# A change to a kernel

A Trainium2 kernel in raw Bass. Each change is traced through the code before it is run; then its result is given, and at the end why.

## The inputs

From the reference program:

~~~python
D_MODEL = 1024
BATCH = 1
SEQ = 512
DEPTH = 1
CTX_LEN = 256
GRID_W = 64
D_SSD = 1024
SSD_HEAD_DIM = 64
SSD_HEADS = D_SSD // SSD_HEAD_DIM
SSD_GROUPS = 4
SSD_HPG = SSD_HEADS // SSD_GROUPS
SSD_STATE = 128
SSD_CONV = 5
SSD_CHUNK = 128
D_CONV = 1024
SC_WIDTH = 3
D_MIX = D_SSD + D_CONV
XBC_DIM = D_SSD + 2 * SSD_GROUPS * SSD_STATE
IN_COLS = D_SSD + XBC_DIM + 2 * SSD_HEADS + 3 * D_CONV
PEER_HEADS = 8
PEER_N_KEYS = 128
PEER_N_EXPERTS = PEER_N_KEYS * PEER_N_KEYS
PEER_TOPK = 16
PEER_QUERY_DIM = 256
PEER_HALF = PEER_QUERY_DIM // 2
PEER_BLOCK = 128
N_MOD = 6
EPS = 1e-6
kernel_name = "hymba_ssd_shortconv_peer_prefix_block"
_drawn_inputs = setup_inputs
def setup_inputs(seed: int = 0) -> dict:
    key = jax.random.key(seed)
    ks = jax.random.split(key, 24)
    nrm = lambda k, shape, s: jax.random.normal(k, shape, jnp.float32) * s
    gain = lambda k, n: 1.0 + nrm(k, (DEPTH, n), 0.05)
    u = jax.random.uniform(ks[10], (DEPTH, 2, SSD_HEADS), jnp.float32)
    dt0 = jnp.exp(u * (np.log(0.1) - np.log(0.001)) + np.log(0.001)).astype(jnp.float32)
    dt_bias = dt0 + jnp.log(-jnp.expm1(-dt0))
    a_log = jnp.log(jax.random.uniform(ks[11], (DEPTH, 2, SSD_HEADS), jnp.float32, 1.0, 16.0))
    return {
        'x': nrm(ks[0], (BATCH, SEQ, D_MODEL), 1.0),
        'c': nrm(ks[1], (BATCH, D_MODEL), 1.0),
        'ctx': nrm(ks[2], (BATCH, CTX_LEN, D_MODEL), 1.0),
        'c_ctx': nrm(ks[3], (D_MODEL,), 1.0),
        'w_ada': nrm(ks[4], (DEPTH, D_MODEL, N_MOD * D_MODEL), 0.5 * D_MODEL ** -0.5),
        'b_ada': nrm(ks[5], (DEPTH, N_MOD * D_MODEL), 0.02),
        'g_pre_mix': gain(ks[6], D_MODEL),
        'g_post_mix': gain(ks[7], D_MODEL),
        'g_pre_ffn': gain(ks[8], D_MODEL),
        'g_post_ffn': gain(ks[9], D_MODEL),
        'w_in': nrm(ks[12], (DEPTH, D_MODEL, IN_COLS), D_MODEL ** -0.5),
        'ssd_conv_w': nrm(ks[13], (DEPTH, SSD_CONV, XBC_DIM), SSD_CONV ** -0.5),
        'ssd_conv_b': nrm(ks[14], (DEPTH, XBC_DIM), 0.02),
        'ssd_dt_bias': dt_bias,
        'ssd_a_log': a_log,
        'ssd_d': 1.0 + nrm(ks[15], (DEPTH, SSD_HEADS), 0.1),
        'ssd_norm_g': gain(ks[16], D_SSD),
        'sc_conv_w': nrm(ks[17], (DEPTH, SC_WIDTH, D_CONV), SC_WIDTH ** -0.5),
        'sc_norm_g': gain(ks[18], D_CONV),
        'w_out': nrm(ks[19], (DEPTH, D_MIX, D_MODEL), D_MIX ** -0.5),
        'peer_w_q': nrm(ks[20], (DEPTH, D_MODEL, PEER_HEADS * PEER_QUERY_DIM), D_MODEL ** -0.5),
        'peer_keys': nrm(ks[21], (DEPTH, PEER_HEADS, 2, PEER_N_KEYS, PEER_HALF), PEER_HALF ** -0.5),
        'peer_u': nrm(ks[22], (DEPTH, PEER_N_EXPERTS, D_MODEL), D_MODEL ** -0.5),
        'peer_v': nrm(ks[23], (DEPTH, PEER_N_EXPERTS, D_MODEL), D_MODEL ** -0.5),
    }
def setup_inputs(seed=0):
    import zlib
    import numpy as np
    out = dict(_drawn_inputs(seed))
    spreads = {}
    factors = {'g_post_ffn': 3.797}
    for name, (base, spread) in spreads.items():
        noise = np.random.default_rng([zlib.crc32(name.encode()), seed]).standard_normal(out[name].shape)
        drawn = base * np.exp(spread * noise) if base else spread * noise
        out[name] = __import__('jax').numpy.asarray(drawn.astype(out[name].dtype))
    for name, factor in factors.items():
        out[name] = (out[name] * factor).astype(out[name].dtype)
    return out
~~~

## The kernel

This version passes the check below. Parts that the changes do not touch are left out, as marked.

~~~python
from collections import deque
from contextlib import ExitStack
import concourse.bass as bass
from concourse import mybir
F32 = mybir.dt.float32
U32 = mybir.dt.uint32
ALU = mybir.AluOpType
ACT = mybir.ActivationFunctionType
AX = mybir.AxisListType.X
P = 128
EPS = 1e-6
KB = 256
# ... lines 13 to 17 left out
def build(nc, x, x_t, ctx_in, ctx_t, rows_a, rows_b, w_ada, w_in, w_dt, conv_w, dt_bias, a_log, d_skip, w_out, w_q, keys,
          uv_tab, out):
    SEQ, D = x.shape[1], x.shape[2]
    CTX = ctx_in.shape[1]
    KD = D // P
    LT, CT = SEQ // P, CTX // P
    NT = LT + CT
    HEADS = dt_bias.shape[2]
    XBC = conv_w.shape[2]
    NXB = XBC // P
    NX = D // P
    NG = (NXB - NX) // 2
    HPG = HEADS // NG
    HD = D // HEADS
    GW = HPG * HD
    NCTX = NX + NG
    NQ, NKEYS = keys.shape[1], keys.shape[2]
    PH = NQ // 2
    NE = PH * TOP
    WCOL = 256
    T_XBC = D // WCOL
    T_GB = T_XBC + XBC // WCOL
    T_GC, T_V = T_GB + D // WCOL, T_GB + 2 * D // WCOL
    WRING = 4
    NA = LT // 2
    HS = NA * P
    halves = (range(NA), range(NA, LT))
    SETUP = ["rowsA", ("ada1", 0), "rowsB", ("ada1", 1), ("ada1T", 0), "rb", ("ada1", 2), ("ada1T", 1), "rbc",
             ("ada1", 3), ("ada1T", 2), ("ada1T", 3)]
    plan = []
    for step in SETUP:
        plan.append(step)
    for ct in range(NXB):
        plan.append(("xl", ct))
        if ct < NCTX:
            plan.append(("xc", ct))
    plan += ["dtl", "dtc", ("z", 0, 0), "dt", "ada2"]
    plan += [("z", hq, 0) for hq in range(1, 4)]
    plan += [("xsT", m, h) for m in range(NT) for h in range(2)] + [("bT", m) for m in range(NT)]
    plan += ["acsT", "acs", "m2T"]
    fwd = [("f", m) for m in range(LT, NT)] + [("f", m) for m in range(LT - 1)]
    bwd = [("b", m) for m in reversed(range(LT, NT))] + [("b", m) for m in reversed(range(1, LT))]
    steps = [s for pair in zip(fwd, bwd) for s in pair]
    projs = [(kind, ct) for ct in range(NX) for kind in ("gc", "v", "gb")]
    NXST = 3
    SCHED = [("x", k) for k in range(NXST)]
    n_proj = 0
    def add_proj():
        nonlocal n_proj
        if n_proj < len(projs):
            SCHED.append(("proj", n_proj))
            n_proj += 1
    for k in range(len(steps)):
        if k % 2 == 0:
            add_proj()
# ... lines 73 to 85 stand in the diff
            if m == LT - 1 and g == 1:
                SCHED.append(("gn", 0))
# ... lines 88 to 94 stand in the diff
        if m + 1 < LT:
            SCHED += [("cb", m + 1), ("r", (m + 1, 0))]
        else:
            SCHED.append(("yT", 0))
        SCHED.append(("off", m))
        add_proj()
        SCHED.append(("out", (m, 0)))
    SCHED.append(("out", (LT - 1, 1)))
    while n_proj < len(projs):
        add_proj()
    for kind, n in SCHED:
        if kind == "proj":
            plan.append((*projs[n], 0))
        elif kind == "step":
            plan += [("st", n, 0), ("st", n, 1)]
        elif kind == "cb":
            plan.append(("cb", n))
        elif kind == "y" and n[1] % 2 == 0:
            plan.append(("y", n[0], n[1] // 2))
        elif kind == "yT":
            plan += [("yT", n, h) for h in range(2)]
        elif kind == "off":
            plan += [(nm, n, h) for nm in ("of", "ob") for h in range(2)]
    plan += [("wa", 0, 0, 1), ("wa", 0, 0, 0), ("ss", 0), ("wa", 0, 1, 1), ("wa", 0, 1, 0)]
    plan += [("yT", 1, h) for h in range(2)] + [("wa", 1, 0, 1)]
    place = {name: (n % NBANK, n // NBANK) for n, name in enumerate(plan)}
    assert len(place) == len(plan)
    NPK = LT * NE
    NBT = NPK // 2
    BT = NE // 2
    BP = TOP
    QB = NQ // 4
    units = [(2 * tp + i, 2 * qh + k) for tp in range(2) for qh in range(QB // 2) for i in range(2) for k in range(2)]
    assert len(set(units)) == LT * QB
    NUA = len(units) // 2
    groups = [(0, 0, (0,)), (0, 0, (1,))]
    groups += [(n // QB, n % QB, (0, 1)) for n in range(1, LT * QB)]
    def unit_steps(u):
        return [("q", *u, 0), ("q", *u, 1), ("qT", *u), ("s", *u)]
    pe_side, act_side, dve_side = ([[] for _ in range(NBT)] for _ in range(3))
    ready = {}
    def query_unit(u, p, gap=2):
        ready[u] = p + 2 * gap + 3
        for item, n in zip(unit_steps(u), (p, p + 1, p + 1 + gap, p + 1 + 2 * gap)):
            pe_side[n].append(item)
            act_side[n + 1].append(item)
    dve_side[1].append(("wad", 1, 1))
    act_side[2].append(("n1", 1))
    for n in range(2):
        dve_side[3 + n].append(("n2", 1, n))
        dve_side[6 + n].append(("n4", 1, n))
    act_side[5].append(("n3", 1))
    pe_side[8].append(("h2T", 1))
    act_side[9].append(("h2T", 1))
    for u, p, gap in zip(units[1:NUA], (0, 9, 11, 13, 17, 20, 23), (1, 1, 1, 1, 2, 2, 2)):
# ... lines 150 to 165 left out
    for n, (kind, ct) in enumerate(projs):
        product(8 + n, ("proj", n))
# ... lines 168 to 170 left out
        elif kind == "gb":
# ... lines 172 to 197 left out
    for i, (kind, m) in enumerate((kind, m) for kind in ("n2", "n4") for m in halves[1]):
# ... lines 199 to 269 left out
    for name, b in ((("wa", 1, 0, 0), 6), (("wa", 1, 1, 1), 7), (("wa", 1, 1, 0), 6)):
        place[name] = (b, used[b])
        used[b] += 1
    qring = []
    for step in PE_SEQ:
        if step[0] == "h2T":
            qring += [("h2T", step[1], h) for h in range(2)]
        elif step[0] == "q" and step[3] == 0:
            qring.append(step[:3])
        elif step[0] in ("qT", "s", "q0", "qT0", "s0", "lr"):
            qring.append(step)
        elif step[0] == "z" and step[2] == 0:
            qring.append(("z", step[1], 1))
        elif step[0] == "proj":
            qring.append((*projs[step[1]], 1))
        elif step[0] == "yT":
            qring += [("yT", step[1], h) for h in range(2)]
        elif step[0] == "ss":
            qring.append(("ss", 1))
        elif step[0] == "wo" and step[3] == 0:
            qring.append((*step[:3], 1))
    for n, name in enumerate(qring):
        place[name] = (n % 4, used[n % 4] + n // 4)
    for t in range(LT):
        for h in range(2):
            b = 4 + 2 * (t % 2) + h
            place["vs", t, h] = (b, used[b] + t // 2)
    with ExitStack() as stack:
        def sb(name, shape, dt=F32):
            return stack.enter_context(nc.sbuf_tensor(name, shape, dt))
        def sem(name):
            return stack.enter_context(nc.semaphore(name))
        arena = sb("arena", [P, 196 * KB])
        def at(kib, *dims):
            n = 1
            for d in dims:
                n *= d
            lo = int(kib * KB)
            v = arena[:, lo:lo + n]
            if len(dims) == 1:
                return v
            names = "abcd"[:len(dims)]
            return v.rearrange(f"p ({' '.join(names)}) -> p {' '.join(names)}", **dict(zip(names, dims)))
        wring = at(0, WRING, KD, WCOL)
        hTl, hTc = at(32, 2, KD, HS), at(48, KD, CTX)
        xbl = at(56, NXB, SEQ)
        xbc_c = at(88, NCTX, CTX)
        zs = at(104, NA, D)
        yB = at(136, NA, D)
        scT = [at(112, NX, HS), at(120, NX, HS)]
        xin = at(164, NT, D)
        junk = at(56, NT, D)
        Bt = at(120, NT, NG * P)
        xs = at(164, NT, D)
        hf = at(56, LT, D)
# ... lines 325 to 331 stand in the diff
        rdiag = at(148, NT, P)
        wada = at(104, 2, KD, WCOL)
        asum = at(152, 2, 2 * WCOL)
        NBLK = P // 32
        apart, fold = at(157, 4 * KD * NBLK), at(157.5, P)
        xst = [at(k, D) for k in (188, 192, 96)]
        mdec = [at(k, HPG * P) for k in (52, 54, 98)]
        NMD = len(mdec)
        yT_A, yT_B = [at(164, NX, P), at(160, NX, P)], at(40, NX, HS)
        wod = [at(k, KD, WCOL) for k in (56, 64, 72, 80)]
        mod2r, acsr = at(134, P), at(138, 2, P)
        x1 = [at(k, NA, D) for k in (32, 144)]
        mixes = [at(144, NA, D), yB]
        h2s = [at(128, NA, D), at(40, NA, D)]
        mix, h2 = ([v[m // NA][:, m % NA] for m in range(LT)] for v in (mixes, h2s))
        x1t = [x1[m // NA][:, m % NA] for m in range(LT)]
        sBt = at(176, 2, 512)
        ROW_GT1, ROW_GT2, ROW_SC2, ROW_SH2 = range(4)
        rows = [at(k, D) for k in (180, 184, 188, 192)]
        all_rows = at(180, 4 * D)
        row_scratch = nc.dram_tensor("row_scratch", (4 * KD, P), F32).ap()
        acs_scratch = nc.dram_tensor("acs_scratch", (2, LT * HEADS, P), F32).ap()
        wqs = [wring[:, n] for n in range(WRING)]
        kTt = at(48, NQ, P)
        h2T = at(120, NA, KD, P)
        scur = [[at(k + 2 * q4, 4, NKEYS) for q4 in range(QB)] for k in (104, 112, 136, 112)]
        qt, qTt = at(152, 2, 512), at(156, 2, 4, P)
        gslot = [at(k, 2 * D) for k in (88, 96, 56, 64, 72, 80, 188, 152, 104, 128, 32, 0, 8)]
        NGS = len(gslot)
        late_rows = at(188, 2 * D)
        vbuf, vacc = at(160, D), at(164, D)
        onehot = at(168, 4, TOP, TOP)
        NDG = 4
        ident, ones = sb("ident", [P, P]), sb("ones", [P, P])
        early = sb("early", [P, 4, P])
        upper, lower, colA, colB = (early[:, n] for n in range(4))
        rowA, rowB = at(132, P), at(133, P)
        A_CW, A_CB, A_NG, A_SG, A_C = 0, 80, 96, 104, 112
        B_SW, B_GPM, B_GQM, B_GPF, B_GQF, B_BA = 0, 24, 32, 40, 48, 56
        nB = 104
        cs = sb("cs", [P, 2, KD])
        mod1 = sb("mod1", [P, 2 * KD, 2])
        mod2 = sb("mod2", [P, 4 * KD])
        ssum, rstd = sb("ssum", [P, NT]), sb("rstd", [P, NT])
        wdt = sb("wdt", [P, KD, 2 * HEADS])
        dtb, alog, drow = sb("dtb", [P, 2 * HEADS]), sb("alog", [P, 2 * HEADS]), sb("drow", [P, HEADS])
        SM = [P, 2, NT, HEADS]
        NSM = 2 * NT * HEADS
        smalls = sb("smalls", [P, 6 * NSM])
        adec, acs, dts, eacs, edec, wst = (
            smalls[:, n * NSM:(n + 1) * NSM].rearrange("p (d m h) -> p d m h", d=2, m=NT) for n in range(6))
        dtx, dta, dte, dtu, dtl, tot = (at(132 + n, 2, NT, HEADS) for n in range(6))
        gss, grs = sb("gss", [P, LT * NG]), sb("grs", [P, LT * NG])
        scss, mss, mrs = sb("scss", [P, LT]), sb("mss", [P, LT]), sb("mrs", [P, LT])
# ... lines 386 to 389 left out
        cbm = [at(k, NG, P) for k in (128, 130)]
        cbd, skip = at(135, NG), at(135.25, 2, HEADS)
        cbi = at(132, NG, P)
# ... lines 393 to 416 left out
        s_cbm, s_ln = sem("cb_products_copied"), sem("steps_logged")
# ... lines 418 to 430 left out
        s_xst = sem("xst_ready")
        s_sq, s_sqa = sem("sc_squared"), sem("sc_squares_added")
        s_m, s_mu, s_y = sem("mdec_ready"), sem("mdec_used"), sem("y_ready")
# ... lines 434 to 448 left out
        s_rowst, s_rowb, s_scA = sem("modulation_rows_stored"), sem("modulation_rows_spread"), sem("sc_scaled")
# ... lines 450 to 472 left out
        def await_filled(eng, name):
            b, n = place[name]
            eng.wait_ge(full[b], n + 1)
        def await_bank(eng, name):
            await_filled(eng, name)
# ... lines 478 to 529 left out
        def _(sp):
            sp.dma_start(rowA, rows_a).then_inc(s_rows, 16)
            for n, (w, j) in enumerate(loads):
                if n == wq_0[0]:
                    await_filled(sp, ("ob", LT - 1, 1))
# ... lines 535 to 539 left out
                if n == wq_0[1]:
                    await_filled(sp, ("ss", 1))
# ... lines 542 to 549 left out
                if n >= WRING:
# ... lines 551 to 553 left out
                    elif user == "wo_first":
                        sp.wait_ge(s_wofirst, 1)
                    else:
                        await_filled(sp, user)
# ... lines 558 to 568 left out
        def _(pool):
# ... lines 570 to 584 left out
            await_filled(pool, ("ada1", 3))
# ... lines 586 to 621 left out
            for kind, n in SCHED:
                if kind == "r":
                    n_r += 1
                    if waiting and n_r >= waiting[0][1] + 3:
                        squares(waiting.pop(0)[0])
                elif kind == "proj" and projs[n][0] == "gb":
# ... lines 628 to 630 left out
            await_filled(pool, ("gb", NX - 1, 0))
            pool.dma_start(x1[0], x[0, 0:HS].rearrange("(m p) d -> p m d", p=P)).then_inc(s_x1, 16)
            await_filled(pool, ("ob", LT - 1, 1))
            pool.dma_start(kTt[:].rearrange("p a b -> p (a b)"), keys.rearrange("d a n -> d (a n)")).then_inc(s_keys, 16)
            for n in range(NPK):
# ... lines 636 to 641 left out
                elif n in (3, 5):
                    await_filled(pool, ("wa", 1, 1, 1 if n == 3 else 0))
                slot = slot_of[n]
                if n in slot_comes:
                    if slot == S_ROWS:
                        pool.wait_ge(s_h2, NA if n // NE < 1 else LT)
                    elif slot == S_QT:
                        await_filled(pool, ("s", *units[NUA - 1]))
                    elif slot == S_SCUR:
                        pool.wait_ge(s_cv, QB + 1)
                    elif slot == S_H2:
                        pool.wait_ge(s_fin, NA)
                    elif slot == S_X1:
                        pool.wait_ge(s_out[0], 16 * NA)
                    else:
                        await_filled(pool, ("q", LT - 1, 2))
# ... lines 658 to 663 left out
        def _(pe):
# ... lines 665 to 693 left out
            for step in SETUP[1:]:
# ... lines 695 to 697 left out
                elif step == "rb":
                    spread("rb", 0, LT)
                elif step == "rbc":
                    spread("rbc", LT, NT)
                elif step[0] == "ada1":
# ... lines 703 to 705 left out
            def project_T(name, w, j, hT):
# ... lines 707 to 709 left out
                for k in range(KD):
                    if name == ("xl", 0):
                        pe.wait_ge(s_hmod[k % 2], k // 2 + 1)
                    elif name == ("xc", 0):
# ... lines 714 to 763 left out
            for m in range(NT):
                src, lo = (xbl, m * P) if m < LT else (xbc_c, (m - LT) * P)
                ps = claim(("bT", m))
                for g in range(NG):
# ... lines 768 to 784 left out
            def proj(n, half=0):
                name = (*projs[n], half)
                project_T(name, weights(proj_load[name]), name[1] % 2, lambda k: hTl[:, half, k, :])
            def step(k):
                d, m = steps[k]
                pe.wait_ge(s_xst, k + 1)
                for h in range(2):
                    ps = claim(("st", k, h))
# ... lines 793 to 796 left out
                    filled(last, ("st", k, h))
            def c_times_b(m):
                ps = claim(("cb", m))
                for g in range(NG):
                    last = mm(ps[:, g * P:(g + 1) * P], xbl[:, NX + g, m * P:(m + 1) * P],
                              xbl[:, NX + NG + g, m * P:(m + 1) * P], start=True, stop=True)
                filled(last, ("cb", m))
            def diagonal(mg):
                m, g = mg
                b = m * NG + g
                name = ("y", m, g // 2)
                yps = claim(name) if g % 2 == 0 else bank_of(name)
                pe.wait_ge(s_m, b + 1)
                for r in range(HPG):
                    h = g * HPG + r
# ... lines 812 to 818 left out
            def entering(m):
                await_read(pe, ("st", len(steps) - 1, 1))
                for nm, hs in (("of", hf), ("ob", hb)):
                    for h in range(2):
                        ps = claim((nm, m, h))
                        for g in range(2):
                            gg = 2 * h + g
                            last = mm(ps[:, g * GW:(g + 1) * GW], xbl[:, NX + NG + gg, m * P:(m + 1) * P],
# ... lines 827 to 836 left out
            parts = {"proj": proj, "step": step, "cb": c_times_b, "y": diagonal, "off": entering,
                     "yT": y_transpose}
            for kind, n in SCHED:
                if kind in parts:
                    parts[kind](n)
# ... lines 842 to 850 left out
            def wo_early(m, np, part, i):
# ... lines 852 to 872 left out
                elif m and np:
                    last.then_inc(s_wou, 1)
                elif m and part:
# ... lines 876 to 962 left out
            def add_row(n):
# ... lines 964 to 976 left out
                else:
                    filled(last, ("vs", t, 1))
                    await_filled(pe, ("vs", t, 1))
# ... lines 980 to 984 left out
            def spread_row(i):
                if i == 0:
                    pe.wait_ge(s_rowb, 32)
                ps = claim(("lr", i))
                filled(mm(ps[:, :], ones[0:1, :], late_rows[0:1, i * 512:(i + 1) * 512], start=True, stop=True), ("lr", i))
            parts = {"lr": spread_row, "h2T": queries_T, "q": query_half, "qT": query_T, "s": scores, "pk": add_rows,
                     "q0": first_query, "qT0": first_query_T, "s0": first_scores, "wa": wo_early,
                     "z": lambda hq, i: z_part(hq, 1, i), "proj": lambda n: proj(n, 1), "yT": y_transpose,
                     "ss": lambda: sum_squares(1), "wo": lambda nq, part, i: wo_part(nq, part, i, 1)}
            for kind, *n in PE_SEQ:
                if kind in parts:
                    parts[kind](*n)
        @block.scalar
        def _(act):
# ... lines 999 to 1001 left out
            act.dma_start(dtb[:], dt_bias.rearrange("a d h -> a (d h)").partition_broadcast(P)[:, 0]).then_inc(s_vec, 16)
            act.dma_start(alog[:], a_log.rearrange("a d h -> a (d h)").partition_broadcast(P)[:, 0]).then_inc(s_vec, 16)
            act.dma_start(drow[:], d_skip.partition_broadcast(P)[:, 0]).then_inc(s_vec, 16)
# ... lines 1005 to 1065 left out
            act.dma_start(row_scratch, mod2r[0:4 * KD]).then_inc(s_rowst, 16)
# ... lines 1067 to 1070 left out
            def load_rows(b):
                act.dma_start(drows[b % NDR], acs_scratch.rearrange("d (b r) t -> d b (r t)", r=HPG)[:, b]
                              .partition_broadcast(P)).then_inc(s_drow[b % NDR], 16)
# ... lines 1074 to 1076 left out
            def group_squares(m):
# ... lines 1078 to 1083 left out
                for g in range(NG):
                    k = m * NG + g
                    A(dst[:, g * GW:(g + 1) * GW], src[:, g * GW:(g + 1) * GW], ACT.Square,
                      accum_out=gss[:, k:k + 1]).then_inc(s_gss, 1)
            def group_root(half):
                act.wait_ge(s_gss, (half + 1) * NA * NG)
                cols = slice(half * NA * NG, (half + 1) * NA * NG)
                A(grs[:, cols], gss[:, cols], ACT.Sqrt, bias=epsc[:, 0:1], scale=1.0 / GW).then_inc(s_groot, 1)
            def sc_root(half):
                await_read(act, ("ss", half))
                A(scss[:, half * NA:(half + 1) * NA], scss[:, half * NA:(half + 1) * NA], ACT.Sqrt, bias=epsc[:, 0:1],
                  scale=1.0 / D).then_inc(s_scr, 1)
            def gate_copy(ct, half):
                ps = await_bank(act, ("gc", ct, half))
                if ct >= 2:
                    await_read(act, ("v", ct - 2, half))
                release(A(gcs[half][:, ct % 2], ps[:, 0:HS], ACT.Copy), ("gc", ct, half))
            def y_drain(m):
                ps = await_bank(act, ("yT", m, 0))
                for k in range(4):
                    last = A(yT_tile(m, k), ps[:, k * P:(k + 1) * P], ACT.Copy,
                             scale=colA[:, A_NG + k:A_NG + k + 1])
                release(last, ("yT", m, 0))
            def sc_scale(ct):
                act.wait_ge(s_sqa, ct + 1)
                A(scT[0][:, ct], scT[0][:, ct], ACT.Copy, scale=colA[:, A_SG + ct:A_SG + ct + 1]).then_inc(s_scA, 1)
            def log_decays(b):
                m, g = b // NG, b % NG
                act.wait_ge(s_drow[b % NDR], 16 * (b // NDR + 1))
                if b == 0:
                    act.wait_ge(s_neg, 1)
                for d in range(2):
                    for r in range(HPG):
                        row = drows[b % NDR][:, d, r * P:(r + 1) * P]
                        A(row, row, ACT.Identity, bias=adec[:, d, m, g * HPG + r:g * HPG + r + 1]).then_inc(s_ldec, 1)
            def first_state(k):
                hs, dst = (hf, 1) if steps[k][0] == "f" else (hb, 2)
                for h in range(2):
                    ps = await_bank(act, ("st", k, h))
                    release(A(hs[:, dst, h * 512:(h + 1) * 512], ps[:, :], ACT.Copy), ("st", k, h))
            for kind, n in SCHED:
                if kind == "step" and n < 2:
                    first_state(n)
                    if n == 1:
                        log_decays(0)
                elif kind == "proj" and projs[n][0] == "gc":
                    ct = projs[n][1]
                    gate_copy(ct, 0)
                    if ct >= 2:
                        sc_scale(ct - 2)
                elif kind == "yT":
                    y_drain(n)
                elif kind == "cb":
                    ps = await_bank(act, ("cb", n))
                    if n >= 2:
                        act.wait_ge(s_m, (n - 1) * NG)
                    ins = A(cbm[n % 2].rearrange("p g l -> p (g l)"), ps[:, :], ACT.Copy)
                    release(ins, ("cb", n))
                    await_read(act, ("cb", n))
                    act.sem_inc(s_cbm, 1)
                elif kind == "r":
                    m, g = n
                    b = m * NG + g
                    act.wait_ge(s_ldsel, b + 1)
# ... lines 1148 to 1154 stand in the diff
                    if b + 1 < LT * NG:
                        log_decays(b + 1)
                    if g == NG - 1 and 1 <= m <= NA:
                        group_squares(m - 1)
                    if n == (NA, NG - 1):
                        group_root(0)
                    if n == (LT - 1, NG - 1):
                        act.wait_ge(s_rowst, 16)
                        act.dma_start(all_rows, row_scratch.rearrange("(a r) p -> a (r p)", a=1)
                                      .partition_broadcast(P)[:, 0]).then_inc(s_rowb, 16)
            for ct in range(NX - 2, NX):
                sc_scale(ct)
            sc_root(0)
            def sc_drain(nq, half):
                ps = await_bank(act, ("wo", nq, 1, half))
                if nq >= 2:
                    await_read(act, ("wo", nq - 2, 0, half))
                for i, m in enumerate(halves[half]):
                    last = A(sBt[:, nq % 2, i * WCOL:(i + 1) * WCOL], ps[:, i * WCOL:(i + 1) * WCOL], ACT.Copy,
                             scale=scss[:, m:m + 1])
                release(last, ("wo", nq, 1, half))
            def sc_early(m, np):
                ps = await_bank(act, ("wa", m, np, 1))
                if m:
                    await_read(act, ("wa", m - 1, np, 0))
                release(A(sBt[:, np], ps[:, :], ACT.Copy, scale=scss[:, m:m + 1]), ("wa", m, np, 1))
            def tiles(m):
                return (m, m + 1) if m < NA else (NA, LT)
            def mix_root(m):
                a, b = tiles(m)
                act.wait_ge(s_mss, b)
                A(mrs[:, a:b], mss[:, a:b], ACT.Sqrt, bias=epsc[:, 0:1], scale=1.0 / D).then_inc(s_mr, 1)
            def x1_squares(m):
                act.wait_ge(s_x1n, m + 1)
                A(mix[m], x1t[m], ACT.Square, accum_out=xss[:, m:m + 1]).then_inc(s_xss, 1)
            def x1_root(m):
                a, b = tiles(m)
                act.wait_ge(s_xss, b)
                A(xrs[:, a:b], xss[:, a:b], ACT.Sqrt, bias=epsc[:, 0:1], scale=1.0 / D).then_inc(s_xr, 1)
            def mix_squares(m):
                if m < NA:
                    for np in range(2):
                        await_read(act, ("wa", m, np, 0))
                else:
                    await_read(act, ("wo", 3, 0, 1))
                if m > 1:
                    act.wait_ge(s_mss, m)
                A(vbuf if m else vacc, mix[m], ACT.Square, accum_out=mss[:, m:m + 1]).then_inc(s_mss, 1)
                if m != NA:
                    mix_root(m)
            def x1_norm(m):
                x1_squares(m)
                if m != NA:
                    x1_root(m)
            act.wait_ge(s_scn, 1)
            for np in range(2):
                sc_early(0, np)
            mix_squares(0)
            y_drain(1)
            x1_norm(0)
            sc_early(1, 0)
            def late_modulation():
                row_done(act, last_before[S_ROWS])
                act.dma_start(late_rows[0:1], row_scratch[2 * KD:4 * KD].rearrange("(a r) p -> a (r p)", a=1)
                              ).then_inc(s_rowb, 16)
            def late_row(i):
                ps = await_bank(act, ("lr", i))
# ... lines 1222 to 1227 left out
            def query_half(m, q4, i):
                if i:
                    u = units.index((m, q4))
                    ps = await_bank(act, ("q", m, q4))
                    if u >= 2:
                        await_filled(act, unit_name("qT", u - 2))
# ... lines 1234 to 1236 left out
            def query_T(m, q4):
                u = units.index((m, q4))
                ps = await_bank(act, ("qT", m, q4))
                if u >= 2:
                    await_filled(act, unit_name("s", u - 2))
# ... lines 1242 to 1317 left out
            def late_proj(n):
# ... lines 1319 to 1331 left out
            parts = {"rows": late_modulation, "lr": late_row, "h2T": queries_T, "q": query_half, "qT": query_T, "s": scores, "rank": gates,
                     "pk": pick, "vs": products, "fin": finish, "z": late_z, "gs": group_squares,
                     "gr": lambda: group_root(1), "proj": late_proj, "sq": late_squares, "yT": y_drain,
                     "sr": lambda: sc_root(1), "wo": late_wo, "n1": mix_squares, "n3": x1_norm,
                     "q0": first_query, "qT0": first_query_T, "s0": first_scores, "wad": sc_early}
            for kind, *n in ACT_SEQ:
                if kind in parts:
                    parts[kind](*n)
        @block.vector
        def _(dve):
# ... lines 1342 to 1481 left out
            post(V.tensor_copy(acs[:].rearrange(flat), ps[:, 0:2 * NSC]))
            read_link(V.tensor_copy(tot.rearrange(flat), ps[:, 2 * NSC:4 * NSC]), "acs")
            link(V.tensor_tensor(wst[:], tot, acs[:], ALU.subtract))
            V.sem_inc(s_acs, 1)
            dve.wait_ge(s_edec, 3)
            link(V.tensor_tensor(wst[:], wst[:], dts[:], ALU.mult))
            await_read(dve, ("xsT", NT - 1, 1))
            await_read(dve, ("xsT", NT - 1, 0))
            def heads(ap):
                return ap.rearrange("p (h d) -> p h d", d=HD)
            def per_head(ap, n=HEADS):
                return ap.unsqueeze(2).to_broadcast([P, n, HD])
            def scaled_x(k):
                d, m = steps[k]
                if k >= NXST:
                    await_filled(dve, ("st", k - NXST, 1))
                V.tensor_tensor(heads(xst[k % NXST]), heads(xs[:, m]), per_head(wst[:, int(d == "b"), m, :]),
                                ALU.mult).then_inc(s_xst, 1)
            def step(k):
                d, m = steps[k]
                di = int(d == "b")
                hs = hf if d == "f" else hb
                order = [s[1] for s in steps if s[0] == d]
                i = order.index(m)
                slots = [1, 0, 1, 2, 3] if d == "f" else [2, 3, 2, 1, 0]
                dst = slots[i]
                if i == 0:
                    return
                for h in range(2):
                    if i == 1:
                        await_read(dve, ("st", k - 2, h))
                    ps = await_bank(dve, ("st", k, h))
                    cols = slice(h * 512, (h + 1) * 512)
                    src = slots[i - 1]
                    link(V.tensor_tensor(heads(hs[:, dst, cols]), heads(hs[:, src, cols]),
                                         per_head(edec[:, di, m, 8 * h:8 * h + 8], 8), ALU.mult))
                    read_link(V.tensor_tensor(hs[:, dst, cols], hs[:, dst, cols], ps[:, :], ALU.add),
                              ("st", k, h))
            wcol = lambda ct, k: colB[:, B_SW + k * NX + ct:B_SW + k * NX + ct + 1]
            def conv(ct, half):
                b = ct % 2
                d, s = rows_of(cv[half][:, b], GRID), rows_of(gcv[half][:, b], GRID)
                await_read(dve, ("gc", ct, half))
                ps = await_bank(dve, ("v", ct, half))
                read_link(V.tensor_tensor(gcv[half][:, b], gcs[half][:, b], ps[:, 0:HS], ALU.mult), ("v", ct, half))
                link(V.tensor_scalar(d, s, wcol(ct, 1), None, ALU.mult))
                link(tap(d, s, 0, SC_K, wcol(ct, 0)))
                link(tap(d, s, 2, SC_K, wcol(ct, 2)))
            def gated(ct, half):
                ps = await_bank(dve, ("gb", ct, half))
                release(V.tensor_tensor(scT[half][:, ct], cv[half][:, ct % 2], ps[:, 0:HS], ALU.mult),
                        ("gb", ct, half))
            def proj(n):
                kind, ct = projs[n]
                if kind == "v":
# ... lines 1537 to 1544 stand in the diff
                link(V.tensor_tensor(s, dts[:, 0, m, :].rearrange("p (g r) -> p g r", r=HPG),
                                     cbd.unsqueeze(2).to_broadcast([P, NG, HPG]), ALU.mult))
                link(V.tensor_tensor(skip[:, m % 2], skip[:, m % 2], drow[:], ALU.add))
            def select_decays(mg):
                m, g = mg
                b = m * NG + g
                dve.wait_ge(s_ldec, 2 * HPG * (b + 1))
                to_end, to_start = (drows[b % NDR][:, d].rearrange("p (r l) -> p r l", l=P) for d in range(2))
                V.copy_predicated(to_end, lower[:].bitcast(U32).unsqueeze(1).to_broadcast([P, HPG, P]),
                                  to_start).then_inc(s_ldsel, 1)
            def decay_matrix(mg):
                m, g = mg
                b = m * NG + g
                if b >= NMD:
                    f = b - NMD
                    if f % 2:
                        await_filled(dve, ("y", f // NG, (f % NG) // 2))
                    else:
                        dve.wait_ge(s_mu, f // 2 + 1)
                dve.wait_ge(s_cbm, m + 1)
                dve.wait_ge(s_dexp, b + 1)
                V.tensor_tensor(mdec[b % NMD].rearrange("p (r l) -> p r l", l=P),
                                cbm[m % 2][:, g].unsqueeze(1).to_broadcast([P, HPG, P]),
# ... lines 1568 to 1573 stand in the diff
                ps = await_bank(dve, ("y", m, h))
                read_link(V.tensor_tensor(y, y, ps[:, :], ALU.add), ("y", m, h))
            def output(md):
                m, di = md
                nm = ("of", "ob")[di]
                for h in range(2):
                    cols = slice(h * 512, (h + 1) * 512)
                    ps = await_bank(dve, (nm, m, h))
                    read_link(V.tensor_tensor(heads(yoff[:, cols]), heads(ps[:, :]),
                                              per_head(eacs[:, di, m, 8 * h:8 * h + 8], 8), ALU.mult),
                              (nm, m, h))
                    link(V.tensor_tensor(yacc[m][:, cols], yacc[m][:, cols], yoff[:, cols], ALU.add))
                if di == 0 or m >= NA:
                    return
                V.tensor_tensor(zs[:, m], zs[:, m], yacc[m], ALU.mult).then_inc(s_y, 1)
                dve.wait_ge(s_y, m + 1)
            def sc_sum(half):
                ps = await_bank(dve, ("ss", half))
                release(V.tensor_copy(scss[:, half * NA:(half + 1) * NA], ps[:, 0:NA]), ("ss", half))
            def group_scale(m):
                if m % NA == 0:
                    dve.wait_ge(s_groot, m // NA + 1)
                    cols = slice(m * NG, (m + NA) * NG)
                    link(V.reciprocal(grs[:, cols], grs[:, cols]))
                y = (zs[:, m] if m < NA else yB[:, m - NA]).rearrange("p (g w) -> p g w", g=NG)
                V.tensor_tensor(y, y, grs[:, m * NG:(m + 1) * NG].unsqueeze(2).to_broadcast([P, NG, GW]),
                                ALU.mult).then_inc(s_yn, 1)
            def sc_inverse(half):
                dve.wait_ge(s_scr, half + 1)
                link(V.reciprocal(scss[:, half * NA:(half + 1) * NA], scss[:, half * NA:(half + 1) * NA]))
                V.sem_inc(s_scn, 1)
            def y_drain(m):
                ps = await_bank(dve, ("yT", m, 1))
                for k in range(4):
                    kk = 4 + k
                    last = V.tensor_scalar(yT_tile(m, kk), ps[:, k * P:(k + 1) * P],
# ... lines 1610 to 1629 stand in the diff
                    V.tensor_tensor(adec[:], dtl, acs[:], ALU.subtract).then_inc(s_neg, 1)
                    step(0)
                elif kind == "diag" and n[1] == 1:
                    while late_proj:
                        proj(late_proj.pop(0))
                    diagonal_part(n)
                elif kind in parts:
                    parts[kind](n)
                    if kind in ("r", "step"):
                        while late_proj:
                            proj(late_proj.pop(0))
            for n in late_proj:
                proj(n)
            def wo_drain(nq, half):
                ps = await_bank(dve, ("wo", nq, 0, half))
                await_read(dve, ("wo", nq, 1, half))
                release(V.tensor_tensor(mixes[half][:, :, nq * WCOL:(nq + 1) * WCOL],
                                        ps[:, :].rearrange("p (m n) -> p m n", m=NA),
                                        sBt[:, nq % 2].rearrange("p (m n) -> p m n", m=NA), ALU.add),
                        ("wo", nq, 0, half))
            def mix_early(m, np):
                ps = await_bank(dve, ("wa", m, np, 0))
                await_read(dve, ("wa", m, np, 1))
                release(V.tensor_tensor(mix[m][:, np * 512:(np + 1) * 512], ps[:, :], sBt[:, np], ALU.add),
                        ("wa", m, np, 0))
            def mixed(m):
                if m < NA:
                    for np in range(2):
                        await_read(dve, ("wa", m, np, 0))
                    dve.wait_ge(s_rowb, 16)
                else:
                    await_read(dve, ("wo", 3, 0, 1))
            def add_mix(m, n=None):
                if n != 1:
                    mixed(m)
                    post(V.tensor_tensor(h2[m], mix[m], rows[ROW_GT1], ALU.mult))
                if n != 0:
                    if m <= NA:
                        dve.wait_ge(s_mr, m + 1)
                        if m < NA:
                            dve.wait_ge(s_x1, 16)
                            cols = slice(m, m + 1)
                        else:
                            dve.wait_ge(s_x1B, 16)
                            cols = slice(NA, LT)
                        post(V.reciprocal(mrs[:, cols], mrs[:, cols]))
                    settle()
                    V.scalar_tensor_tensor(out=x1t[m], in0=h2[m], scalar=mrs[:, m:m + 1], in1=x1t[m],
                                           op0=ALU.mult, op1=ALU.add).then_inc(s_x1n, 1)
            def modulated(m, n=None):
                if n != 1:
                    dve.wait_ge(s_x1n, m + 1)
                    if m == NA:
                        await_read(dve, ("lr", 3))
                    post(V.tensor_tensor(h2[m], x1t[m], rows[ROW_SC2], ALU.mult))
# ... lines 1685 to 1725 left out
            def rank(g):
# ... lines 1727 to 1733 left out
                for i in range(nh):
                    step = post(V.tensor_tensor(cand[i].rearrange("p (a b) -> p a b", a=TOP),
# ... lines 1736 to 1752 left out
                step = post(V.tensor_tensor(oh, kab[:, 0:nl].unsqueeze(3).to_broadcast(shape),
# ... lines 1754 to 1756 left out
                step = post(V.tensor_tensor(oh, oh, si[:, 0:nl].unsqueeze(2).to_broadcast(shape), ALU.mult))
# ... lines 1758 to 1763 left out
                step = post(V.scalar_tensor_tensor(out=e[:, 0:nh, 0], in0=e[:, 0:nh, 0], scalar=float(NKEYS),
# ... lines 1765 to 1781 left out
            def pick(j):
# ... lines 1783 to 1813 left out
                for n in (2 * j, 2 * j + 1):
                    if by_pe(n):
                        continue
# ... lines 1817 to 1834 left out
            def finish(t, n):
                if t == LT - 1:
                    if n == 1:
                        link(V.tensor_tensor(h2[t], vacc, rows[ROW_GT2], ALU.mult))
                    elif n == 3:
# ... lines 1840 to 1849 left out
                elif n == 3:
# ... lines 1851 to 1869 left out
            parts = {"rank": rank_end, "norm": gate_norm, "pk": pick, "vs": products, "fin": finish,
# ... lines 1871 to 1874 left out
            for kind, *n in DVE_SEQ:
                if kind in parts:
                    parts[kind](*n)
# ... lines 1878 to 1914 left out
~~~

## The check

Each version is built for the chip and then run in the instruction-level simulator with its race detector on. The run must end, and the outputs must be finite and agree with the reference within bounds. A version can fail by a data race, a semaphore race, a deadlock, NaN or inf, wrong values, a read of memory that it has not written, or a refusal by the build. The simulator fills memory that was never written with NaN and refuses most reads of bytes that still belong to an earlier tile.

## Change 1, to the kernel above

~~~diff
--- before.py
+++ after.py
@@ -73,13 +73,15 @@
         if k == len(steps) - 2:
             SCHED.append(("cb", 0))
         SCHED.append(("step", k))
+        if k in (len(steps) - 5, len(steps) - 4):
+            SCHED.append(("r", (0, k - len(steps) + 5)))
         if k == len(steps) - 2:
-            SCHED += [("r", (0, 0)), ("m", (0, 0))]
+            SCHED += [("m", (0, 0)), ("m", (0, 1))]
         if k + NXST < len(steps):
             SCHED.append(("x", k + NXST))
     for m in range(LT):
         for g in range(NG):
-            if m or g:
+            if m or g > 1:
                 SCHED.append(("m", (m, g)))
             if m and g == 0:
                 SCHED.append(("out", (m - 1, 1)))
@@ -88,7 +90,7 @@
             add_proj()
             if g == 2:
                 SCHED.append(("diag", (m, 0)))
-            if g + 1 < NG:
+            if g + 1 < NG and (m or g):
                 SCHED.append(("r", (m, g + 1)))
             SCHED.append(("y", (m, g)))
         SCHED.append(("diag", (m, 1)))
@@ -325,7 +327,7 @@
         hb = at(144, LT, D)
         gcs, gcv, cv = [[at(k + n, 2, HS) for k in (88, 144)] for n in (0, 2, 4)]
         sq, sqacc = [[at(k + n, HS) for k in (88, 144)] for n in (6, 7)]
-        drows = [at(k, 2, HPG * P) for k in (100, 48, 188)]
+        drows = [at(k, 2, HPG * P) for k in (100, 48, 180)]
         NDR = len(drows)
         mrow1 = at(140, 2 * D)
         dtT = at(100, NT * P)
@@ -1148,7 +1150,7 @@
                     A(drows[b % NDR][:, 0], drows[b % NDR][:, 0], ACT.Exp).then_inc(s_dexp, 1)
                     if b + 2 < LT * NG:
                         if b == 0:
-                            await_filled(act, ("st", len(steps) - 1, 1))
+                            act.wait_ge(s_xst, 2 * CT)
                         else:
                             act.wait_ge(s_m, b)
                         load_rows(b + 2)
@@ -1537,8 +1539,7 @@
                     conv(ct, 0)
                 elif kind == "gb":
                     gated(ct, 0)
-            def c_times_b(m):
-                dve.wait_ge(s_cbm, m + 1)
+            def skip_weights(m):
                 link(V.tensor_tensor(cbi, cbm[m % 2], ident[:].unsqueeze(1).to_broadcast([P, NG, P]), ALU.mult))
                 link(V.tensor_reduce(out=cbd, in_=cbi, axis=mybir.AxisListType.X, op=ALU.add))
                 s = skip[:, m % 2].rearrange("p (g r) -> p g r", r=HPG)
@@ -1568,6 +1569,8 @@
                                 drows[b % NDR][:, 0].rearrange("p (r l) -> p r l", l=P), ALU.mult).then_inc(s_m, 1)
             def diagonal_part(mh):
                 m, h = mh
+                if h == 0:
+                    skip_weights(m)
                 cols = slice(h * 512, (h + 1) * 512)
                 y = yacc[m][:, cols]
                 link(V.tensor_tensor(heads(y), heads(xs[:, m, cols]), per_head(skip[:, m % 2, 8 * h:8 * h + 8], 8), ALU.mult))
@@ -1610,20 +1613,12 @@
                                            colA[:, A_NG + kk:A_NG + kk + 1], None, ALU.mult)
                 release(last, ("yT", m, 1))
             await_read(dve, ("z", 3, 0))
-            parts = {"x": scaled_x, "step": step, "cb": c_times_b,
+            parts = {"x": scaled_x, "step": step,
                      "r": select_decays, "m": decay_matrix, "diag": diagonal_part, "out": output,
                      "gn": lambda n: [group_scale(m) for m in halves[0]], "yT": y_drain}
             late_proj = []
             for kind, n in SCHED:
-                if kind == "cb" and n == 0:
-                    c_times_b(0)
-                    select_decays((0, 0))
-                    while late_proj:
-                        proj(late_proj.pop(0))
-                    decay_matrix((0, 0))
-                elif kind in ("r", "m") and n == (0, 0):
-                    continue
-                elif kind == "proj":
+                if kind == "proj":
                     late_proj.append(n)
                 elif kind == "step" and n == 0:
                     dve.wait_ge(s_ln, 1)
~~~

### Trace

1. The diff, hunk by hunk.
   - Hunk 1 (`SCHED`, step loop): `("r", (0, 0))` and `("r", (0, 1))` move to k = `len(steps) - 5` and `len(steps) - 4`. `("m", (0, 0))` and `("m", (0, 1))` follow step `len(steps) - 2`. The chunk loop's `m` condition becomes `m or g > 1`.
   - Hunk 2: the chunk loop no longer appends `("r", (0, 1))`.
   - Hunk 3: `drows[2]` moves from KiB 188 to KiB 180.
   - Hunk 4 (ScalarE, b = 0): the wait before `load_rows(2)` becomes `s_xst >= 2 * CT`.
   - Hunk 5: `c_times_b` on VectorE becomes `skip_weights` and loses its wait on `s_cbm`.
   - Hunk 6: `diagonal_part` calls `skip_weights(m)` when h == 0.
   - Hunk 7: the VectorE dispatch loses `"cb"` and the special case for `cb` 0. `r` and `m` of (0, 0) are now dispatched like the others.

2. Constants. LT = 4, CT = 2, NT = 6, NG = 4, HPG = 4, NXST = 3. `fwd` is f4 f5 f0 f1 f2 and `bwd` is b5 b4 b3 b2 b1. So `steps` has ten entries: f4 b5 f5 b4 f0 b3 f1 b2 f2 b1.
   With S for step and P for proj, the new `SCHED` opens: x0 x1 x2, P0 S0 x3, S1 x4, P1 S2 x5, S3 x6, P2 S4 x7, S5 r(0,0) x8, P3 S6 r(0,1) x9, S7, P4 cb0 S8 m(0,0) m(0,1), S9.
   Chunk 0 follows: y(0,0), r(0,2), y(0,1), m(0,2), diag(0,0), r(0,3), y(0,2), m(0,3), y(0,3), diag(0,1), with projections between. Each r and m of chunk 0 appears exactly once.

3. Does the move shift PSUM banks? `plan` takes entries only from proj, step, cb, y, yT and off, whose relative order is unchanged. `place` is therefore the same, and this question closes.

4. Does the new `drows[2]` overwrite live data? One entry is 2 * 4 * 128 * 4 = 4096 bytes, so it covers KiB 180 to 184. `xs = at(164, NT, D)` puts `xs[:, 4]` exactly there. The printed readers of `xs` are `scaled_x` and `diagonal_part`, the latter with m < 4.
   Chunk 4 is read by `scaled_x` for k = 0 (f4) and k = 3 (b4). Each `scaled_x` does `.then_inc(s_xst, 1)` on VectorE, which the Trainium skill's PSUM page describes as a strict FIFO queue. `s_xst >= 4` therefore follows x3, and `act.wait_ge(s_xst, 2 * CT)` covers both reads. The old conflict with `xst[0]` at KiB 188 is gone too.
   The place of `yoff` is left out, so a clash with it cannot be judged.

5. Can ScalarE reach r(0,0)? At S1 it runs `first_state(1)` and `log_decays(0)`, which waits for `s_neg >= 1`. VectorE posts that at S0 before `step(0)`. The eight increments of `s_ldec` then let `select_decays((0, 0))` pass `s_ldec >= 8`. VectorE reaches it after S5 and raises `s_ldsel` to 1.
   ScalarE at r(0,0), b = 0, waits for `s_ldsel >= 1`, runs Exp (`s_dexp` = 1), waits for `s_xst >= 4`, loads rows 2 and calls `log_decays(1)`. VectorE has already issued x3 to x7 by then. Nothing blocks here.

6. r(0,1), b = 1. VectorE runs `select_decays((0, 1))` after S6, with `s_ldec >= 16` from `log_decays(1)`, so `s_ldsel` reaches 2. ScalarE passes `act.wait_ge(s_ldsel, b + 1)` and runs Exp, giving `s_dexp` = 2.
   Then `b + 2 < LT * NG` is 3 < 16, b is not 0, and `act.wait_ge(s_m, b)` asks for `s_m >= 1`. The wait is needed: `load_rows(3)` refills `drows[3 % 3]`, the slot that `decay_matrix` of b = 0 reads.

7. Who gives `s_m` = 1? The printed producer is `decay_matrix`, through `.then_inc(s_m, 1)`. Its first call is m(0,0), placed after S8. Before its `tensor_tensor`, with m = 0, it executes `dve.wait_ge(s_cbm, m + 1)`, which is `s_cbm >= 1`. The `b >= NMD` branch does not apply at b = 0, and `s_dexp >= 1` already holds.

8. Who gives `s_cbm` = 1? ScalarE does, in its `kind == "cb"` branch: it copies bank ("cb", 0) into `cbm[0]`, runs `await_read`, then `act.sem_inc(s_cbm, 1)`. That branch is reached for cb0 at k = 8, later in the same ScalarE loop over `SCHED` than r(0,1) at k = 6.
   Could some other path release it? The ScalarE loop is printed whole, with the lines of hunk 4, and it treats cb0 in this one place. PE filling ("cb", 0) only sets `full[b]`, and the filled bank waits for ScalarE's copy.
   The cycle is:
   - ScalarE at r(0,1) waits for `s_m >= 1`.
   - `s_m` comes from VectorE's m(0,0), which waits for `s_cbm >= 1`.
   - `s_cbm` comes from ScalarE's cb0, behind r(0,1) in ScalarE's own stream.
   This does not depend on timing.

9. Was the cycle absent before? The old order had cb0, S8, r(0,0), m(0,0), and r(0,1) only in the chunk loop. ScalarE had posted `s_cbm` = 1 before it asked for `s_m >= 1`. Moving r(0,1) to k = 6 put it ahead of cb0, while cb0 stayed at k = 8.

10. Does anything stop the machine earlier? S6 and S7 on VectorE need PE's state products and `xst`. x9 waits for ("st", 6, 1), which PE fills once `s_xst` is 7. P3 is gc of ct = 1, and ScalarE's `gate_copy` for it sits before S6, so the v product of P4 has its gate. VectorE therefore reaches m(0,0) and stops there. PE stops no later than y(0,0), at `pe.wait_ge(s_m, b + 1)`.

11. The lost `s_cbm` wait in `skip_weights`. diag(0,0) is issued after m(0,0), m(0,1) and m(0,2), each of which waits for `s_cbm >= 1`. For m = 1, diag(1,0) follows m(1,0), which waits for `s_cbm >= 2`. `cbm` is thus written before `skip_weights` reads it.
    Is `cbm[m % 2]` refilled too early? ScalarE's cb2 waits for `s_m >= 4`, i.e. m(0,3), which follows diag(0,0) and its `skip_weights(0)` on VectorE. cb3 waits for `s_m >= 8`, likewise behind diag(1,0). This suspicion closes.

12. GpSimd's `n_r` counting. Moving the `r` entries changes when `squares` is emitted relative to the `gb` entries. Lines 628 to 630 are left out, so their effect is not judged. It is not needed for the verdict.

13. Weighing. The relocated `drows[2]` is covered for its printed readers, and `skip_weights` is ordered by the `decay_matrix` waits. The early r(0,1) closes a certain circular wait between ScalarE and VectorE through `s_m` and `s_cbm`, met on every schedule around step 8 and before chunk 0 has any output. The forecast is that the run does not end and is reported as a deadlock.

Verdict before the run: it deadlocks (chance of passing: 3 in 100).

### Result

The version deadlocked.

~~~text
DeadlockException: Deadlock detected!
simulate(): machine quiescent with 22 timeline(s) still parked — deadlock:
  Core 0: DVE waits for ACT, ACT waits for DVE.
  Core 0: DVE is stuck at I-9675 (EventSemaphore, just before kernel.py:1567): cb_products_copied (Sem137) is 0 and must be >= 1. ACT I-6170 (EventSemaphore, just before kernel.py:1102) would add 1, but comes 10 instructions after I-6157, where ACT is stuck; 3 more instructions would add to it.
  Core 0: ACT is stuck at I-6157 (DMACopy, kernel.py:1074): mdec_ready (Sem175) is 0 and must be >= 1. DVE I-9676 (TensorTensor, kernel.py:1567) would add 1, but comes 1 instruction after I-9675, where DVE is stuck; 15 more instructions would add to it.
  Core 0: PL is stuck at I-421 (TensorTensor, kernel.py:619): bank7_free (Sem115) is 11 and must be >= 12. ACT I-6293 (Activation, kernel.py:1102) would add 1, but comes 100 instructions after I-6157, where ACT is stuck; 9 more instructions would add to it.
  Core 0: PE is stuck at I-3277 (Matmult, kernel.py:815): mdec_ready (Sem
~~~

## Trying a fix

Steps 8 and 9 found it: DVE's `cb_products_copied` 0 of 1 and ACT's `mdec_ready` 0 of 1 are that cycle. The copy of `("cb", 0)` must precede r(0,1) in `SCHED`; moving it before S6 keeps the early r entries.

~~~diff
--- before.py
+++ after.py
@@ -71,5 +71,5 @@
         if k % 2 == 0:
             add_proj()
-        if k == len(steps) - 2:
+        if k == len(steps) - 4:
             SCHED.append(("cb", 0))
         SCHED.append(("step", k))
~~~

ScalarE now raises `s_cbm` before r(0,1) asks for `s_m >= 1`, so m(0,0) can run after S8. `cbm[0]` lies on `Bt[:, 4]`, last used by S3, which PE issues before the moved product. `plan` and PE's claims shift together between S6 and S8, with P3 released in time. The unprinted place of `yoff` against `drows[2]` remains the chief risk. Chance of passing: 82 in 100.

The patched version passed the check.

The pass confirms that posting `s_cbm` before r(0,1) breaks the cycle; the patched version was not run on a chip. The patch cures the fault and keeps every hunk, none tested alone. "must precede r(0,1)" is too strong: delaying only `load_rows(3)` and its wait until after cb0 would also break it. ScalarE still waits at r(0,1) until m(0,0), after S8, with `log_decays(2)` behind it. The try's points on the banks and on the last use of `Bt[:, 4]` rest partly on left-out lines (`NBANK`, `claim` and the matmuls of PE's `step`); for these only the passing run speaks.

## Why change 1 failed

The deciding rule is in the code: a wait cannot pass if the increment it needs depends on a later item of the waiting engine's own stream. Before the change, the order cb0, m(0,0), r(0,1) protected the slot-reuse wait `act.wait_ge(s_m, b)`. The Trainium skill's page on hangs lists unsatisfiable semaphore waits as a cause, so a chip would hang too (not run).

The trace in hindsight. The forecast of a deadlock was right. Steps 6 to 8 decided it, and the message bears out both waits, each with its semaphore still at 0. The run also settles step 10's question: VectorE got as far as m(0,0). It did not settle the later uses of the relocated `drows[2]` or step 11's `skip_weights` order. The patched version keeps both and showed no race in the simulator. Step 4 left `yoff` and step 12 left GpSimd's squares open on left-out lines; neither carried the verdict, and the passing run showed no fault from either.

To carry over. When a step moves earlier in a schedule shared by several engines, list every wait in its branch on each engine, slot-reuse waits included. Check that no needed increment depends on a later item of the same engine's stream.
